# A change to a kernel

A Trainium2 kernel in raw Bass for eight cores. Each change is traced through the code before it is run; then its result is given, and at the end why.

## The inputs

From the reference program:

~~~python
D_MODEL = 2048
BATCH = 1
SEQ = 256
DEPTH = 1
D_MIX = D_MODEL
D_CONV = D_MIX // 2
CONV_GROUPS = 16
CONV_WIDTH = 3
D_MLSTM = D_MIX - D_CONV
MLSTM_HEADS = 4
MLSTM_HEAD_DIM = D_MLSTM // MLSTM_HEADS
MLSTM_CHUNK = 64
N_KEYS = 128
N_EXPERTS = N_KEYS * N_KEYS
PEER_HEADS = 8
PEER_TOPK = 16
D_KEY = 256
PEER_BLOCK = 128
EPS = 1e-6
D_IN_PROJ = 3 * D_CONV + 4 * D_MLSTM + 2 * MLSTM_HEADS
kernel_name = "hymba_conv_mlstm_peer_layer"
_drawn_inputs = setup_inputs
def setup_inputs(seed: int = 0) -> dict:
    key = jax.random.key(seed)
    ks = jax.random.split(key, 16)
    f32 = jnp.float32
    nrm = lambda k, shape, s: jax.random.normal(k, shape, f32) * s
    x = jax.random.normal(ks[0], (BATCH, SEQ, D_MODEL), f32)
    norm_mix_g = 1.0 + nrm(ks[1], (DEPTH, D_MODEL), 0.02)
    w_in = nrm(ks[2], (DEPTH, D_MODEL, D_IN_PROJ), D_MODEL ** -0.5)
    b_igate = nrm(ks[3], (DEPTH, MLSTM_HEADS), 0.1)
    b_fgate = jnp.linspace(3.0, 6.0, MLSTM_HEADS, dtype=f32)[None, :] + nrm(ks[4], (DEPTH, MLSTM_HEADS), 0.1)
    conv_w = nrm(ks[5], (DEPTH, CONV_WIDTH, D_CONV), CONV_WIDTH ** -0.5)
    mlstm_norm_g = 1.0 + nrm(ks[6], (DEPTH, D_MLSTM), 0.02)
    w_out = nrm(ks[7], (DEPTH, D_MIX, D_MODEL), D_MIX ** -0.5)
    norm_ffn_g = 1.0 + nrm(ks[8], (DEPTH, D_MODEL), 0.02)
    w_query = nrm(ks[9], (DEPTH, D_MODEL, PEER_HEADS * D_KEY), D_MODEL ** -0.5)
    sub_keys_1 = nrm(ks[10], (DEPTH, N_KEYS, D_KEY // 2), (D_KEY // 2) ** -0.5)
    sub_keys_2 = nrm(ks[11], (DEPTH, N_KEYS, D_KEY // 2), (D_KEY // 2) ** -0.5)
    expert_u = nrm(ks[12], (DEPTH, N_EXPERTS, D_MODEL), D_MODEL ** -0.5)
    expert_v = nrm(ks[13], (DEPTH, N_EXPERTS, D_MODEL), PEER_HEADS ** -0.5)
    norm_final_g = 1.0 + nrm(ks[14], (D_MODEL,), 0.02)
    return {"x": x, "norm_mix_g": norm_mix_g, "w_in": w_in, "b_igate": b_igate,
            "b_fgate": b_fgate, "conv_w": conv_w, "mlstm_norm_g": mlstm_norm_g,
            "w_out": w_out, "norm_ffn_g": norm_ffn_g, "w_query": w_query,
            "sub_keys_1": sub_keys_1, "sub_keys_2": sub_keys_2, "expert_u": expert_u,
            "expert_v": expert_v, "norm_final_g": norm_final_g}
def setup_inputs(seed=0):
    import zlib
    import numpy as np
    out = dict(_drawn_inputs(seed))
    spreads = {}
    factors = {'b_igate': 200.0, 'mlstm_norm_g': 11.384, 'norm_final_g': 21.516, 'norm_ffn_g': 11.915}
    for name, (base, spread) in spreads.items():
        noise = np.random.default_rng([zlib.crc32(name.encode()), seed]).standard_normal(out[name].shape)
        drawn = base * np.exp(spread * noise) if base else spread * noise
        out[name] = __import__('jax').numpy.asarray(drawn.astype(out[name].dtype))
    for name, factor in factors.items():
        out[name] = (out[name] * factor).astype(out[name].dtype)
    return out
~~~

## The kernel

This version passes the check below. Parts that the changes do not touch are left out, as marked.

~~~python
from contextlib import ExitStack
import concourse.bass as bass
from concourse import mybir
ALU = mybir.AluOpType
ACT = mybir.ActivationFunctionType
AX_X = mybir.AxisListType.X
F32 = mybir.dt.float32
U32 = mybir.dt.uint32
P = 128
CORES = 8
EPS = 1e-6
LOWEST = -3.4028234663852886e38
FAR = 1e30
EXP_FLOOR = -200.0
T, D = 256, 2048
OWN = T // CORES
C = D // P
UC = C // 2
NH, DH = 4, 256
DC, DM = 1024, 1024
NK, DK = 128, 128
PH, TOPK = 8, 16
HALF = TOPK // 2
BLOCK = D // 4
UW = 2048
MATRICES = (("q", 8), ("k", 8), ("cx", 8), ("cc", 8), ("v", 8), ("cb", 8), ("o", 8), ("out", 16),
            ("query0", 8), ("query1", 8))
FIRST = {}
WEIGHT_TILES = 0
for _name, _n in MATRICES:
    FIRST[_name] = WEIGHT_TILES
    WEIGHT_TILES += _n
SLOTS = 16
SHARES = 4
NAMED_BANKS = ((4, 7, 6, 4), (4, 5, 6, 7))
SPREAD_BANKS = (5, 7)
SMALL = {}
SMALL_W = 0
# ... lines 39 to 42 left out
def hybrid_layer(nc, x, small, gains, weights, expert_u, expert_v, out):
    with ExitStack() as ctx:
        def sb(name, shape, dt=F32):
            return ctx.enter_context(nc.sbuf_tensor(name, shape, dt))
        def sem(name):
            return ctx.enter_context(nc.semaphore(name))
# ... lines 49 to 51 left out
        work = sb("work", [P, 2 * D])
        gate_w = work[:, :].rearrange("p (g k m) -> p g k m", g=2, m=P)
        G = work[:, 0:D]
        GT = work[:, D:2 * D].rearrange("p (k m) -> p k m", m=P)
# ... lines 56 to 61 left out
        place = sb("place", [P, T])
        part = lambda name: smalls[:, SMALL[name]]
        same_token, iota16 = part("same_token"), place[:, 0:TOPK]
# ... lines 65 to 69 left out
        Z, E, LF, F_SUM, A, ONES, VALID = (rows[:, i, :] for i in range(7))
        SEEN_BIAS = rows[:, 3, :]
# ... lines 72 to 75 left out
        mixT = sb("mixT", [P, C, OWN])
        x1, xn2, u_nat = G[:, 0:BLOCK], G[:, BLOCK:2 * BLOCK], G[:, 3 * BLOCK:4 * BLOCK]
        xn2T = G[:, 2 * BLOCK:3 * BLOCK].rearrange("p (c m) -> p c m", m=P)
# ... lines 79 to 85 left out
        X_SQ, X_MS, X_ROOT, X_INV, X_TMP = (col(2 * i, 2) for i in range(5))
        M_MAX, F_OWN, M_T, LIMIT, NQ, DEN = (col(10 + i) for i in range(6))
        SQ, MS, ROOT, INV, TMP, WARM, EPS_COL, TOKEN_AHEAD = (col(16 + i) for i in range(8))
        area = x_nat[:, :, :].rearrange("p a d -> p (a d)")
        taken = [0]
        def after_window(words):
            taken[0] += words
            assert taken[0] <= 2 * D
            return area[:, taken[0] - words:taken[0]]
        pairs = lambda n: after_window(2 * n).rearrange("p (s n) -> p s n", s=2)
# ... lines 96 to 100 left out
        match = after_window(2 * TOPK * TOPK).rearrange("p (s k a) -> p s k a", s=2, a=TOPK)
        idx_f = pairs(TOPK)
        gate, dots, acts = pairs(TOPK), pairs(TOPK), pairs(TOPK)
        total = after_window(2)
        spread = after_window(2 * TOPK * OWN).rearrange("p (g k t) -> p g k t", g=2, t=OWN)
        idx, v_idx = sb("idx", [P, 2, TOPK], U32), sb("v_idx", [P, 2, TOPK], U32)
        unused = after_window(TOPK)
        own_spot, count = after_window(TOPK), after_window(TOPK * OWN)
        used = after_window(TOPK)
        nonzero = match.rearrange("p s k a -> p (s k a)").rearrange("p (k t) -> p k t", t=OWN)
        per_share = lambda: after_window(SHARES * TOPK).rearrange("p (r k) -> p r k", k=TOPK)
        four = lambda n: after_window(n * SHARES).rearrange("p (i r) -> p i r", r=SHARES)
        spot_i, spot_f, key, top_key = after_window(TOPK).bitcast(U32), after_window(TOPK), after_window(TOPK), after_window(HALF)
        share_key, share_i, share_acts, share = four(1), four(3).bitcast(U32), per_share(), four(1)
        alone, share_f, same_key = ([after_window(TOPK) for _ in range(3)], [four(3) for _ in range(3)],
                                    [per_share() for _ in range(3)])
        turned = sxT[:, :, :].rearrange("p k m -> p (k m)")
        named = (turned, work[:, D - TOPK:2 * D - TOPK])
        own_names, named_or_own = work[:, 2 * D - TOPK:2 * D], work[:, D - TOPK:2 * D]
        to_column = [t.rearrange("p (r n) -> p r n", r=SHARES) for t in (turned, work[:, D:2 * D], turned)]
        to_row = [rows[:, 2 * i:2 * i + 2, :].rearrange("p a t -> p (a t)").rearrange("p (r m) -> p r m", m=P)
                  for i in range(3)]
        products = [xnT[:, i * UC:(i + 1) * UC, :].rearrange("p k t -> p (k t)") for i in range(2)]
        ps = ctx.enter_context(nc.psum_tensor("ps", [P, 8, 512], F32))
        flat = ps[:, :, :].rearrange("p b n -> p (b n)")
# ... lines 126 to 157 left out
        s_done, s_copied, soft_in, soft_out, idx_ready, acts_ready, v_idx_ready, spread_ready = (
            sem("s_done"), sem("s_copied"), sem("soft_in"), sem("soft_out"), sem("idx_ready"), sem("acts_ready"),
            sem("v_idx_ready"), sem("spread_ready"))
        idx_named, names_copied, shares_found, routes_ready, shares_ready, main_ready, mixed = (
            sem("idx_named"), sem("names_copied"), sem("shares_found"), sem("routes_ready"), sem("shares_ready"),
            sem("main_ready"), sem("mixed"))
        spots_known = sem("spots_known")
        y_sum_done, y_root_done, out_ready = (
            sem("y_sum_done"), sem("y_root_done"), sem("out_ready"))
        def slot(n):
            return n % SLOTS
        def wait_landed(eng, n):
            if n < WEIGHT_TILES:
                eng.wait_ge(landed[slot(n)], 16 * (n // SLOTS + 1))
            else:
                eng.wait_ge(gathered[slot(n)], 16 * ((n - WEIGHT_TILES) // SLOTS + 1))
        def u_tile(g, k):
            return WEIGHT_TILES + TOPK * g + k
        def v_tile(g, k):
            return u_tile(g, k) + 2 * TOPK
        def last_of(name):
            return FIRST[name] + dict(MATRICES)[name]
        def free_slot(eng, n):
            before = n - SLOTS
            if before < 0:
                return
            if before < WEIGHT_TILES:
                eng.wait_ge(tile_used, before + 1)
                return
            m = before - WEIGHT_TILES
            if m < 2 * TOPK:
                eng.wait_ge(dotted, m + 1)
            else:
                eng.wait_ge(summed, m - 2 * TOPK + 1)
        with nc.Block() as block:
            @block.sync
            def _(sp):
                for a in range(2):
                    sp.dma_start(x_nat[:, a, :], x[a * P:(a + 1) * P, :]).then_inc(x_landed[a], 16)
                for n in range(WEIGHT_TILES):
                    free_slot(sp, n)
                    sp.dma_start(ring[:, slot(n), :], weights[n]).then_inc(landed[slot(n)], 16)
                sp.wait_ge(out_ready, 1)
                sp.dma_start(out[:, 0:T], x1[:, 0:T]).then_inc(out_stored, 16)
                sp.wait_ge(out_stored, 16)
                sp.wait_ge(rest_stored, 16)
            @block.gpsimd
            def _(pool):
                pool.memset(ident, 0.0).then_inc(constants, 1)
                pool.iota(place[:, :], [[1, T]], base=0, channel_multiplier=0,
                          allow_small_or_imprecise_dtypes=True).then_inc(constants, 1)
                pool.wait_ge(constants, 2)
                pool.affine_select(out=ident, in_=ident, compare_op=ALU.not_equal, fill=1.0, base=0,
                                   pattern=[[-1, P]], channel_multiplier=1).then_inc(constants, 1)
                pool.wait_ge(small_landed, 16)
                for g in range(2):
                    src = part("gate_w").rearrange("p (k n) -> p k n", k=C)[:, :, g * NH:(g + 1) * NH]
                    nc.gpsimd.tensor_copy(gate_w[:, g, :, :].rearrange("p k (h t) -> p k h t", h=NH),
                                          src.unsqueeze(3).broadcast_to([P, C, NH, OWN])).then_inc(gate_w_ready, 1)
                pool.wait_ge(sx_done, 4)
                pool.iota(own_spot, [[P, TOPK]], base=P, channel_multiplier=1,
                          allow_small_or_imprecise_dtypes=True).then_inc(spots_known, 1)
                pool.iota(count, [[1, TOPK * OWN]], base=0, channel_multiplier=0,
                          allow_small_or_imprecise_dtypes=True).then_inc(spots_known, 1)
                def routes(i):
                    pool.wait_ge(shares_found, i + 1)
                    pool.wait_ge(spots_known, 2)
                    for r in range(SHARES):
                        last = nc.gpsimd.tensor_scalar(to_row[i][:, r, :], place[:, 0:P], share_f[i][:, 1, r:r + 1], None, ALU.is_equal)
                    last.then_inc(routes_ready, 1)
                    for r in range(SHARES):
                        last = nc.gpsimd.tensor_scalar(to_column[i][:, r, :], count, share_f[i][:, 2, r:r + 1], None, ALU.is_equal)
                    last.then_inc(routes_ready, 1)
                for g in range(2):
                    for k in range(TOPK):
                        if g == 1 and k == HALF:
                            routes(1)
                        if k % HALF == 0:
                            pool.wait_ge(idx_ready, 2 * g + k // HALF + 1)
                        n = u_tile(g, k)
                        free_slot(pool, n)
                        pool.indirect_dma_start(
                            ring[:, slot(n), :], None, expert_u,
                            bass.IndirectOffsetOnAxis(ap=idx[:, g, k:k + 1], axis=0))\
                            .then_inc(gathered[slot(n)], 16)
                    if g == 1:
                        pool.wait_ge(mixed, 1)
                    routes(2 * g)
                for g in range(2):
                    pool.wait_ge(v_idx_ready, g + 1)
                    for k in range(TOPK):
                        n = v_tile(g, k)
                        free_slot(pool, n)
                        pool.indirect_dma_start(
                            ring[:, slot(n), :], None, expert_v,
                            bass.IndirectOffsetOnAxis(ap=v_idx[:, g, k:k + 1], axis=0),
                            bounds_check=NK * NK - 1, oob_is_err=False).then_inc(gathered[slot(n)], 16)
            @block.tensor
            def _(pe):
                def weight_tile(n):
                    wait_landed(pe, n)
                    return ring[:, slot(n), :]
                def project(name, lhs, groups, bank, after=None):
                    rows_of, width = P // groups, 1024 // groups
                    for i in range(8):
                        w = weight_tile(FIRST[name] + i)
                        for kk in range(2):
                            k = 2 * i + kk
                            for g in range(groups):
                                last = nc.tensor.matmul(
                                    ps[g * rows_of:(g + 1) * rows_of, bank, 0:width], lhs(k, g),
                                    w[:, kk * 1024 + g * width:kk * 1024 + (g + 1) * width],
                                    start=k == 0, stop=k == C - 1)
                        last.then_inc(tile_used, 1)
                        if after is not None and i in after:
                            after[i]()
                own = lambda k, g: xnT[:, k, T - OWN:T]
                own_and_before = lambda k, g: xnT[:, k, T - 64:T]
                pe.wait_ge(constants, 3)
# ... lines 277 to 307 left out
                def turn_G(j):
                    pe.wait_ge(G_copied, j + 1)
                    if j >= 2:
                        pe.wait_ge(GT_ready, j - 1)
                    for c in range(4):
                        last = nc.tensor.transpose(ps[:, 2 + j % 2, c * P:(c + 1) * P],
                                                   G[:, j * BLOCK + c * P:j * BLOCK + (c + 1) * P], ident)
                    last.then_inc(G_turned, 1)
# ... lines 316 to 374 left out
                for bank in (5, 7):
                    nc.tensor.matmul(ps[:, bank, 0:1], same_token, SQ, start=True, stop=True).then_inc(sum_done, 1)
                pe.wait_ge(xn2_ready, 1)
                for c in range(4):
# ... lines 379 to 383 left out
                last.then_inc(rep_done, 1)
                def name_quarter(g, i):
                    pe.wait_ge(idx_ready, 2 * g + i // 2 + 1)
                    bank = NAMED_BANKS[g][i]
                    for k in range(4):
                        last = nc.tensor.matmul(ps[:, bank, k * P:(k + 1) * P],
                                                idx_f[:, g, 4 * i + k:4 * i + k + 1].broadcast_to([P, P]), ident,
                                                start=True, stop=True)
                    last.then_inc(idx_named, 1)
                def name_first_half():
                    pe.wait_ge(s_copied, 1)
                    name_quarter(0, 0)
                    name_quarter(0, 1)
                def name_second_half():
                    name_quarter(0, 2)
                    pe.wait_ge(names_copied, 1)
                    name_quarter(0, 3)
                pe.wait_ge(xn2T_ready, 1)
                for g in range(2):
                    project(f"query{g}", lambda k, h: xn2T[:, k % 4, k // 4 * OWN:(k // 4 + 1) * OWN], NH, 4 + g,
                            after=({}, {4: name_first_half, 5: name_second_half})[g])
                    pe.wait_ge(q_copied, g + 2)
                    for c in range(2):
                        last = nc.tensor.transpose(ps[:, 4 + g, T + c * P:T + (c + 1) * P],
# ... lines 408 to 411 left out
                        last = nc.tensor.matmul(ps[:, 7 - g, s * NK:(s + 1) * NK], qT[:, s, :], keys[:, s, :],
                                                start=True, stop=True)
                    last.then_inc(s_done, 1)
                pe.wait_ge(names_copied, 4)
                pe.wait_ge(s_copied, 2)
                for i in range(4):
                    name_quarter(1, i)
                pe.wait_ge(names_copied, 5)
                nc.tensor.matmul(ps[:, 4, :], ident, x1, start=True, stop=False, skip_group_check=True)
                def main_part(g, start, stop):
                    pe.wait_ge(main_ready, g + 1)
                    return nc.tensor.matmul(ps[:, SPREAD_BANKS[g], :], ident,
                                            spread[:, g, :, :].rearrange("p k t -> p (k t)"), start=start, stop=stop,
                                            skip_group_check=True)
                def shared_part(i, start, stop):
                    pe.wait_ge(shares_ready, i + 1)
                    for r in range(SHARES):
                        last = nc.tensor.matmul(ps[:, SPREAD_BANKS[(i + 1) // 2], :], to_row[i][:, r, :], to_column[i][:, r, :],
                                                start=start and r == 0, stop=stop and r == SHARES - 1,
                                                skip_group_check=True)
                    return last
                pe.wait_ge(names_copied, 8)
                main_part(0, True, False)
                shared_part(0, False, True).then_inc(mixed, 1)
                shared_part(1, True, False)
                for g in range(2):
                    pe.wait_ge(spread_ready, g + 1)
                    for k in range(TOPK):
                        if g == 0 and k == 4:
                            shared_part(2, False, False)
                            main_part(1, False, True).then_inc(mixed, 1)
                        v = weight_tile(v_tile(g, k))
                        for b in range(4):
# ... lines 445 to 449 left out
                for bank in (5, 7):
                    nc.tensor.matmul(ps[:, bank, 0:1], same_token, SQ, start=True, stop=True).then_inc(y_sum_done, 1)
            @block.scalar
            def _(act):
# ... lines 454 to 501 left out
                act.wait_ge(tile_used, last_of("cb"))
                nc.scalar.activation(cb_sb, ps[:, 1, 0:T], ACT.Copy).then_inc(cb_copied, 1)
                act.wait_ge(tile_used, last_of("o"))
                nc.scalar.activation(sig_o, ps[:, 3, 0:DH], ACT.Sigmoid).then_inc(o_ready, 1)
# ... lines 506 to 508 left out
                nc.scalar.activation(xn2, x1, ACT.Square, accum_out=SQ).then_inc(squared, 1)
                act.wait_ge(sum_done, 1)
                nc.scalar.activation(ROOT, ps[:, 5, 0:1], ACT.Sqrt, scale=1.0 / D, bias=EPS_COL).then_inc(root_done, 1)
                for g in range(2):
                    act.wait_ge(tile_used, last_of(f"query{g}"))
                    nc.scalar.activation(q_sb[:, :], ps[:, 4 + g, 0:T], ACT.Copy).then_inc(q_copied, 1)
                    act.wait_ge(s_done, g + 1)
                    nc.scalar.activation(scores[:, :, :].rearrange("p s n -> p (s n)"), ps[:, 7 - g, 0:2 * NK], ACT.Copy)\
                        .then_inc(s_copied, 1)
                    act.wait_ge(soft_in, g + 1)
                    nc.scalar.activation(gate[:, g, :], gate[:, g, :], ACT.Exp).then_inc(soft_out, 1)
                    for i in range(4):
                        act.wait_ge(idx_named, 4 * g + i + 1)
                        nc.scalar.activation(named[g][:, i * BLOCK:(i + 1) * BLOCK], ps[:, NAMED_BANKS[g][i], :], ACT.Copy)\
                            .then_inc(names_copied, 1)
                for g in range(2):
                    act.wait_ge(dotted, TOPK * (g + 1))
                    nc.scalar.activation(acts[:, g, :], dots[:, g, :], ACT.Gelu).then_inc(acts_ready, 1)
                    act.wait_ge(mixed, g + 1)
                    nc.scalar.activation(spread[:, g, :, :].rearrange("p k t -> p (k t)"), ps[:, SPREAD_BANKS[g], :], ACT.Copy)\
                        .then_inc(spread_ready, 1)
                nc.scalar.activation(WARM, WARM, ACT.Sqrt)
                act.wait_ge(summed, 2 * TOPK)
                nc.scalar.activation(xn2, ps[:, 4, :], ACT.Square, accum_out=SQ).then_inc(squared, 1)
                act.wait_ge(y_sum_done, 1)
                nc.scalar.activation(ROOT, ps[:, 5, 0:1], ACT.Sqrt, scale=1.0 / D, bias=EPS_COL).then_inc(y_root_done, 1)
                act.wait_ge(out_ready, 2)
                act.dma_start(out[:, T:], x1[:, T:]).then_inc(rest_stored, 16)
            @block.vector
            def _(dve):
                steps = [0]
                def chain(ins):
                    steps[0] += 1
                    ins.then_inc(dve_step, 1)
                    dve.wait_ge(dve_step, steps[0])
                def inverse_root(ms, root, inv, tmp):
                    chain(nc.vector.reciprocal(inv, root))
                    chain(nc.vector.scalar_tensor_tensor(out=tmp, in0=inv, scalar=-0.5, in1=inv, op0=ALU.mult, op1=ALU.mult))
                    chain(nc.vector.tensor_tensor(tmp, tmp, ms, ALU.mult))
                    chain(nc.vector.scalar_tensor_tensor(out=inv, in0=tmp, scalar=1.5, in1=inv, op0=ALU.add, op1=ALU.mult))
# ... lines 549 to 612 left out
                def tap(w, dst):
                    return nc.vector.tensor_tensor(dst, uT[:, :, 30 + w:30 + w + OWN],
                                                   taps[:, w, :].unsqueeze(2).broadcast_to([P, 8, OWN]), ALU.mult)
# ... lines 616 to 639 left out
                def inverse_root_of_mean(summed_up, rooted):
                    dve.wait_ge(summed_up, 2)
                    chain(nc.vector.tensor_scalar(MS, ps[:, 7, 0:1], 1.0 / D, EPS, ALU.mult, ALU.add))
                    dve.wait_ge(rooted, 1)
                    chain(nc.vector.reciprocal(INV, ROOT))
                    chain(nc.vector.scalar_tensor_tensor(out=TMP, in0=INV, scalar=MS, in1=INV, op0=ALU.mult, op1=ALU.mult))
                    chain(nc.vector.tensor_scalar(TMP, TMP, -0.5, 1.5, ALU.mult, ALU.add))
# ... lines 647 to 655 left out
                def top8(groups):
                    for src, values, places, _ in groups:
                        last = nc.vector.max(values[:, 0:HALF], src)
                    chain(last)
                    for src, values, places, _ in groups:
                        last = nc.vector.max_index(places[:, 0:HALF], values[:, 0:HALF], src)
                    return last
                def next8(groups):
                    for src, values, _, spare in groups:
                        last = nc.vector.match_replace(spare, values[:, 0:HALF], src, LOWEST)
                    chain(last)
                    for _, values, _, spare in groups:
                        last = nc.vector.max(values[:, HALF:], spare)
                    chain(last)
                    for _, values, places, spare in groups:
                        last = nc.vector.max_index(places[:, HALF:], values[:, HALF:], spare)
                    return last
# ... lines 673 to 686 left out
                def query_turned(g):
                    dve.wait_ge(q_turned, g + 2)
                    nc.vector.tensor_copy(qT[:, :, :].rearrange("p c m -> p (c m)"), ps[:, 4 + g, T:2 * T])\
                        .then_inc(qT_ready, 1)
                def choose(g):
                    dve.wait_ge(s_copied, g + 1)
                    by_key = [(scores[:, s, :], top_v[:, s, :], top_i[:, s, :], left[:, s, 0:NK]) for s in range(2)]
                    chain(top8(by_key))
                    chain(next8(by_key))
                    chain(nc.vector.tensor_tensor(cand.rearrange("p (a b) -> p a b", b=TOPK),
                                                  top_v[:, 0, :].unsqueeze(2).broadcast_to([P, TOPK, TOPK]),
                                                  top_v[:, 1, :].unsqueeze(1).broadcast_to([P, TOPK, TOPK]), ALU.add))
                    nc.vector.tensor_copy(top_f, top_i)
                    by_pair = [(cand, best_v, best_i, left[:, 0, :])]
                    chain(top8(by_pair))
                    experts_of(g, 0)
                    chain(next8(by_pair))
                    experts_of(g, 1)
                    nc.vector.tensor_scalar(gate[:, g, :], best_v[:, :], best_v[:, 0:1], None, ALU.subtract)\
                        .then_inc(soft_in, 1)
                    dve.wait_ge(soft_out, g + 1)
                    chain(nc.vector.tensor_reduce(total[:, g:g + 1], gate[:, g, :], AX_X, ALU.add))
                    chain(nc.vector.reciprocal(total[:, g:g + 1], total[:, g:g + 1]))
                    chain(nc.vector.tensor_scalar(gate[:, g, :], gate[:, g, :], total[:, g:g + 1], None, ALU.mult))
                def dot(g, k):
                    n = u_tile(g, k)
                    done = TOPK * g + k
                    if done >= 2:
                        dve.wait_ge(dotted, done - 1)
                    wait_landed(dve, n)
                    u = ring[:, slot(n), :]
                    nc.vector.scalar_tensor_tensor(out=products[k % 2], in0=u, scalar=1.0, in1=x_rep, op0=ALU.mult, op1=ALU.mult,
                                                   accum_out=dots[:, g, k:k + 1]).then_inc(dotted, 1)
                def find_shares(i):
                    dve.wait_ge(names_copied, (4, 8, 8)[i])
                    table = (named[0], named_or_own, named[1])[i]
                    for half in (slice(0, HALF), slice(HALF, TOPK)):
                        last = nc.vector.max_index(spot_i[:, half], idx_f[:, i // 2, half], table)
                    chain(last)
                    chain(nc.vector.tensor_scalar(spot_f, spot_i, float(P), None, ALU.add))
                    if i != 1:
                        dve.wait_ge(spots_known, 1)
                        chain(nc.vector.tensor_tensor(key, spot_f, own_spot, ALU.not_equal))
                        chain(nc.vector.tensor_tensor(key, key, spot_f, ALU.mult))
                    else:
                        chain(nc.vector.scalar_tensor_tensor(out=key, in0=spot_f, scalar=float(P + TOPK * P),
                                                             in1=spot_f, op0=ALU.is_lt, op1=ALU.mult))
                        chain(nc.vector.tensor_tensor(key, key, alone[0], ALU.mult))
                    chain(nc.vector.max(top_key, key))
                    chain(nc.vector.tensor_scalar(share_key[:, 0, :], top_key[:, 0:SHARES], 0.5, None, ALU.max))
                    nc.vector.tensor_scalar(alone[i], key, share_key[:, 0, SHARES - 1:SHARES], None, ALU.is_lt)
                    nc.vector.tensor_tensor(same_key[i], key.unsqueeze(1).broadcast_to([P, SHARES, TOPK]),
                                            share_key[:, 0, :].unsqueeze(2).broadcast_to([P, SHARES, TOPK]), ALU.is_equal)
                    chain(nc.vector.tensor_copy(share_i[:, 2, :], share_key[:, 0, :]))
                    nc.vector.tensor_scalar(share_i[:, 0, :], share_i[:, 2, :], 7, None, ALU.logical_shift_right)
                    chain(nc.vector.tensor_scalar(share_i[:, 1, :], share_i[:, 2, :], P - 1, None, ALU.bitwise_and))
                    chain(nc.vector.tensor_copy(share_f[i][:, 0:2, :], share_i[:, 0:2, :]))
                    nc.vector.tensor_scalar(share_f[i][:, 2, :], share_f[i][:, 0, :], float(OWN), TOKEN_AHEAD, ALU.mult, ALU.add)\
                        .then_inc(shares_found, 1)
                def give_shares(i):
                    chain(nc.vector.tensor_tensor(share_acts, same_key[i],
                                                  acts[:, i // 2, :].unsqueeze(1).broadcast_to([P, SHARES, TOPK]), ALU.mult))
                    chain(nc.vector.tensor_reduce(share[:, 0, :], share_acts, AX_X, ALU.add))
                    dve.wait_ge(routes_ready, 2 * (i + 1))
                    nc.vector.tensor_tensor(to_row[i], to_row[i], share[:, 0, :].unsqueeze(2).broadcast_to([P, SHARES, P]),
                                            ALU.mult).then_inc(shares_ready, 1)
                def weigh(g):
                    dve.wait_ge(acts_ready, g + 1)
                    chain(nc.vector.tensor_tensor(acts[:, g, :], acts[:, g, :], gate[:, g, :], ALU.mult))
                    lists = ((0, 1), (2,))[g]
                    for i in lists:
                        give_shares(i)
                    for i in lists:
                        chain(nc.vector.tensor_tensor(acts[:, g, :], acts[:, g, :], alone[i], ALU.mult))
                    nc.vector.tensor_tensor(spread[:, g, :, :], acts[:, g, :].unsqueeze(2).broadcast_to([P, TOPK, OWN]),
                                            same_token[:, 0:OWN].unsqueeze(1).broadcast_to([P, TOPK, OWN]), ALU.mult)\
                        .then_inc(main_ready, 1)
                def pick_rows(g):
                    dve.wait_ge(spread_ready, g + 1)
                    chain(nc.vector.tensor_scalar(nonzero, spread[:, g, :, :], 0.0, None, ALU.not_equal))
                    chain(nc.vector.tensor_reduce(used, nonzero, AX_X, ALU.max))
                    chain(nc.vector.tensor_scalar(unused, used, 0.0, float(NK * NK), ALU.is_equal, ALU.mult))
                    nc.vector.tensor_tensor(v_idx[:, g, :], unused, idx[:, g, :], ALU.add).then_inc(v_idx_ready, 1)
                query_turned(0)
                choose(0)
                nc.vector.tensor_copy(own_names, idx_f[:, 0, :])
                chain(nc.vector.scalar_tensor_tensor(out=cand[:, 0:OWN], in0=place[:, 0:OWN], scalar=-float(OWN),
                                                     in1=same_token[:, 0:OWN], op0=ALU.add, op1=ALU.mult))
                chain(nc.vector.tensor_reduce(TOKEN_AHEAD, cand[:, 0:OWN], AX_X, ALU.add))
                find_shares(0)
                query_turned(1)
                choose(1)
                dve.wait_ge(rep_done, 1)
                for k in range(4):
                    dot(0, k)
                find_shares(1)
                find_shares(2)
                for k in range(4, TOPK):
                    dot(0, k)
                dot(1, 0)
                weigh(0)
                dot(1, 1)
                dot(1, 2)
                pick_rows(0)
                for k in range(3, TOPK):
                    dot(1, k)
                weigh(1)
                pick_rows(1)
                dve.wait_ge(squared, 2)
                chain(nc.vector.tensor_tensor(x1, ps[:, 4, :], g_final[:, :], ALU.mult))
                inverse_root_of_mean(y_sum_done, y_root_done)
                for half in (slice(0, T), slice(T, 2 * T)):
                    nc.vector.tensor_scalar(x1[:, half], x1[:, half], INV, TMP, ALU.mult, ALU.mult).then_inc(out_ready, 1)
def build_program():
    nc = bass.Bass("TRN2", target_bir_lowering=False)
    dram = lambda name, shape, kind="ExternalInput": nc.dram_tensor(name, shape, F32, kind=kind).ap()
    hybrid_layer(nc, dram("x_window", (T, D)), dram("small", (P, SMALL_W)), dram("gains", (4, 2 * BLOCK + P)),
                 dram("weights", (WEIGHT_TILES, P, UW)), dram("expert_u", (NK * NK, D)), dram("expert_v", (NK * NK, D)),
                 dram("out", (P, BLOCK), "ExternalOutput"))
    return nc
# ... lines 807 to 812 left out
    def two_chunks(w):
        return w.reshape(8, 2, P, 1024).transpose(0, 2, 1, 3).reshape(8, P, UW)
# ... lines 815 to 848 left out
~~~

## The check

Each version is built for the chip and then run in the instruction-level simulator with its race detector on. The run must end, and the outputs must be finite and agree with the reference within bounds. A version can fail by a data race, a semaphore race, a deadlock, NaN or inf, wrong values, a read of memory that it has not written, or a refusal by the build. The simulator fills memory that was never written with NaN and refuses most reads of bytes that still belong to an earlier tile.

## Change 1, to the kernel above

~~~diff
--- before.py
+++ after.py
@@ -32,7 +32,8 @@
     WEIGHT_TILES += _n
 SLOTS = 16
 SHARES = 4
-NAMED_BANKS = ((4, 7, 6, 4), (4, 5, 6, 7))
+NAMED_BANKS = (4, 7, 5, 6)
+COUNT_BANK = 6
 SPREAD_BANKS = (5, 7)
 SMALL = {}
 SMALL_W = 0
@@ -104,10 +105,9 @@
         total = after_window(2)
         spread = after_window(2 * TOPK * OWN).rearrange("p (g k t) -> p g k t", g=2, t=OWN)
         idx, v_idx = sb("idx", [P, 2, TOPK], U32), sb("v_idx", [P, 2, TOPK], U32)
-        unused = after_window(TOPK)
+        unused, sharers, kept = after_window(TOPK), after_window(TOPK), after_window(TOPK)
         own_spot, count = after_window(TOPK), after_window(TOPK * OWN)
-        used = after_window(TOPK)
-        nonzero = match.rearrange("p s k a -> p (s k a)").rearrange("p (k t) -> p k t", t=OWN)
+        beyond = pairs(TOPK)
         per_share = lambda: after_window(SHARES * TOPK).rearrange("p (r k) -> p r k", k=TOPK)
         four = lambda n: after_window(n * SHARES).rearrange("p (i r) -> p i r", r=SHARES)
         spot_i, spot_f, key, top_key = after_window(TOPK).bitcast(U32), after_window(TOPK), after_window(TOPK), after_window(HALF)
@@ -161,7 +161,8 @@
         idx_named, names_copied, shares_found, routes_ready, shares_ready, main_ready, mixed = (
             sem("idx_named"), sem("names_copied"), sem("shares_found"), sem("routes_ready"), sem("shares_ready"),
             sem("main_ready"), sem("mixed"))
-        spots_known = sem("spots_known")
+        spots_known, counted, beyond_ready, apart_ready = (
+            sem("spots_known"), sem("counted"), sem("beyond_ready"), sem("apart_ready"))
         y_sum_done, y_root_done, out_ready = (
             sem("y_sum_done"), sem("y_root_done"), sem("out_ready"))
         def slot(n):
@@ -219,19 +220,9 @@
                           allow_small_or_imprecise_dtypes=True).then_inc(spots_known, 1)
                 pool.iota(count, [[1, TOPK * OWN]], base=0, channel_multiplier=0,
                           allow_small_or_imprecise_dtypes=True).then_inc(spots_known, 1)
-                def routes(i):
-                    pool.wait_ge(shares_found, i + 1)
-                    pool.wait_ge(spots_known, 2)
-                    for r in range(SHARES):
-                        last = nc.gpsimd.tensor_scalar(to_row[i][:, r, :], place[:, 0:P], share_f[i][:, 1, r:r + 1], None, ALU.is_equal)
-                    last.then_inc(routes_ready, 1)
-                    for r in range(SHARES):
-                        last = nc.gpsimd.tensor_scalar(to_column[i][:, r, :], count, share_f[i][:, 2, r:r + 1], None, ALU.is_equal)
-                    last.then_inc(routes_ready, 1)
+                wait_landed(pool, FIRST["query1"] + 5)
                 for g in range(2):
                     for k in range(TOPK):
-                        if g == 1 and k == HALF:
-                            routes(1)
                         if k % HALF == 0:
                             pool.wait_ge(idx_ready, 2 * g + k // HALF + 1)
                         n = u_tile(g, k)
@@ -240,9 +231,6 @@
                             ring[:, slot(n), :], None, expert_u,
                             bass.IndirectOffsetOnAxis(ap=idx[:, g, k:k + 1], axis=0))\
                             .then_inc(gathered[slot(n)], 16)
-                    if g == 1:
-                        pool.wait_ge(mixed, 1)
-                    routes(2 * g)
                 for g in range(2):
                     pool.wait_ge(v_idx_ready, g + 1)
                     for k in range(TOPK):
@@ -257,7 +245,7 @@
                 def weight_tile(n):
                     wait_landed(pe, n)
                     return ring[:, slot(n), :]
-                def project(name, lhs, groups, bank, after=None):
+                def project(name, lhs, groups, bank):
                     rows_of, width = P // groups, 1024 // groups
                     for i in range(8):
                         w = weight_tile(FIRST[name] + i)
@@ -269,8 +257,6 @@
                                     w[:, kk * 1024 + g * width:kk * 1024 + (g + 1) * width],
                                     start=k == 0, stop=k == C - 1)
                         last.then_inc(tile_used, 1)
-                        if after is not None and i in after:
-                            after[i]()
                 own = lambda k, g: xnT[:, k, T - OWN:T]
                 own_and_before = lambda k, g: xnT[:, k, T - 64:T]
                 pe.wait_ge(constants, 3)
@@ -384,24 +370,16 @@
                 last.then_inc(rep_done, 1)
                 def name_quarter(g, i):
                     pe.wait_ge(idx_ready, 2 * g + i // 2 + 1)
-                    bank = NAMED_BANKS[g][i]
+                    if g == 1:
+                        pe.wait_ge(names_copied, i + 1)
                     for k in range(4):
-                        last = nc.tensor.matmul(ps[:, bank, k * P:(k + 1) * P],
+                        last = nc.tensor.matmul(ps[:, NAMED_BANKS[i], k * P:(k + 1) * P],
                                                 idx_f[:, g, 4 * i + k:4 * i + k + 1].broadcast_to([P, P]), ident,
                                                 start=True, stop=True)
                     last.then_inc(idx_named, 1)
-                def name_first_half():
-                    pe.wait_ge(s_copied, 1)
-                    name_quarter(0, 0)
-                    name_quarter(0, 1)
-                def name_second_half():
-                    name_quarter(0, 2)
-                    pe.wait_ge(names_copied, 1)
-                    name_quarter(0, 3)
                 pe.wait_ge(xn2T_ready, 1)
                 for g in range(2):
-                    project(f"query{g}", lambda k, h: xn2T[:, k % 4, k // 4 * OWN:(k // 4 + 1) * OWN], NH, 4 + g,
-                            after=({}, {4: name_first_half, 5: name_second_half})[g])
+                    project(f"query{g}", lambda k, h: xn2T[:, k % 4, k // 4 * OWN:(k // 4 + 1) * OWN], NH, 4 + g)
                     pe.wait_ge(q_copied, g + 2)
                     for c in range(2):
                         last = nc.tensor.transpose(ps[:, 4 + g, T + c * P:T + (c + 1) * P],
@@ -412,10 +390,10 @@
                         last = nc.tensor.matmul(ps[:, 7 - g, s * NK:(s + 1) * NK], qT[:, s, :], keys[:, s, :],
                                                 start=True, stop=True)
                     last.then_inc(s_done, 1)
-                pe.wait_ge(names_copied, 4)
                 pe.wait_ge(s_copied, 2)
-                for i in range(4):
-                    name_quarter(1, i)
+                for g in range(2):
+                    for i in range(4):
+                        name_quarter(g, i)
                 pe.wait_ge(names_copied, 5)
                 nc.tensor.matmul(ps[:, 4, :], ident, x1, start=True, stop=False, skip_group_check=True)
                 def main_part(g, start, stop):
@@ -430,14 +408,25 @@
                                                 start=start and r == 0, stop=stop and r == SHARES - 1,
                                                 skip_group_check=True)
                     return last
+                def count_sharers(i, start, stop):
+                    pe.wait_ge(routes_ready, i + 1)
+                    for r in range(SHARES):
+                        last = nc.tensor.matmul(ps[:, COUNT_BANK, :], to_row[i][:, r, :], to_column[i][:, r, :],
+                                                start=start and r == 0, stop=stop and r == SHARES - 1,
+                                                skip_group_check=True)
+                    last.then_inc(counted, 1)
                 pe.wait_ge(names_copied, 8)
+                count_sharers(0, True, True)
+                pe.wait_ge(beyond_ready, 1)
+                count_sharers(1, True, False)
                 main_part(0, True, False)
                 shared_part(0, False, True).then_inc(mixed, 1)
                 shared_part(1, True, False)
+                count_sharers(2, False, True)
                 for g in range(2):
                     pe.wait_ge(spread_ready, g + 1)
                     for k in range(TOPK):
-                        if g == 0 and k == 4:
+                        if g == 0 and k == HALF:
                             shared_part(2, False, False)
                             main_part(1, False, True).then_inc(mixed, 1)
                         v = weight_tile(v_tile(g, k))
@@ -509,24 +498,44 @@
                 nc.scalar.activation(xn2, x1, ACT.Square, accum_out=SQ).then_inc(squared, 1)
                 act.wait_ge(sum_done, 1)
                 nc.scalar.activation(ROOT, ps[:, 5, 0:1], ACT.Sqrt, scale=1.0 / D, bias=EPS_COL).then_inc(root_done, 1)
+                def copy_names(g):
+                    for i in range(4):
+                        act.wait_ge(idx_named, 4 * g + i + 1)
+                        nc.scalar.activation(named[g][:, i * BLOCK:(i + 1) * BLOCK], ps[:, NAMED_BANKS[i], :], ACT.Copy)\
+                            .then_inc(names_copied, 1)
+                def routes(i):
+                    act.wait_ge(shares_found, i + 1)
+                    act.wait_ge(spots_known, 2)
+                    for r in range(SHARES):
+                        nc.scalar.activation(to_row[i][:, r, :], place[:, 0:P], ACT.Abs,
+                                             bias=share_f[i][:, 1, r:r + 1]).then_inc(apart_ready, 1)
+                        nc.scalar.activation(to_column[i][:, r, :], count, ACT.Abs,
+                                             bias=share_f[i][:, 2, r:r + 1]).then_inc(apart_ready, 1)
+                    act.wait_ge(apart_ready, 2 * SHARES * (i + 1))
+                    nc.scalar.activation(to_row[i], to_row[i], ACT.Relu, scale=-1.0, bias=ONES[:, 0:1])
+                    nc.scalar.activation(to_column[i], to_column[i], ACT.Relu, scale=-1.0, bias=ONES[:, 0:1])\
+                        .then_inc(routes_ready, 1)
                 for g in range(2):
                     act.wait_ge(tile_used, last_of(f"query{g}"))
                     nc.scalar.activation(q_sb[:, :], ps[:, 4 + g, 0:T], ACT.Copy).then_inc(q_copied, 1)
                     act.wait_ge(s_done, g + 1)
                     nc.scalar.activation(scores[:, :, :].rearrange("p s n -> p (s n)"), ps[:, 7 - g, 0:2 * NK], ACT.Copy)\
                         .then_inc(s_copied, 1)
+                    if g == 1:
+                        copy_names(0)
                     act.wait_ge(soft_in, g + 1)
                     nc.scalar.activation(gate[:, g, :], gate[:, g, :], ACT.Exp).then_inc(soft_out, 1)
-                    for i in range(4):
-                        act.wait_ge(idx_named, 4 * g + i + 1)
-                        nc.scalar.activation(named[g][:, i * BLOCK:(i + 1) * BLOCK], ps[:, NAMED_BANKS[g][i], :], ACT.Copy)\
-                            .then_inc(names_copied, 1)
+                copy_names(1)
+                routes(0)
+                routes(1)
                 for g in range(2):
                     act.wait_ge(dotted, TOPK * (g + 1))
                     nc.scalar.activation(acts[:, g, :], dots[:, g, :], ACT.Gelu).then_inc(acts_ready, 1)
                     act.wait_ge(mixed, g + 1)
                     nc.scalar.activation(spread[:, g, :, :].rearrange("p k t -> p (k t)"), ps[:, SPREAD_BANKS[g], :], ACT.Copy)\
                         .then_inc(spread_ready, 1)
+                    if g == 0:
+                        routes(2)
                 nc.scalar.activation(WARM, WARM, ACT.Sqrt)
                 act.wait_ge(summed, 2 * TOPK)
                 nc.scalar.activation(xn2, ps[:, 4, :], ACT.Square, accum_out=SQ).then_inc(squared, 1)
@@ -740,58 +749,67 @@
                     chain(nc.vector.tensor_copy(share_i[:, 2, :], share_key[:, 0, :]))
                     nc.vector.tensor_scalar(share_i[:, 0, :], share_i[:, 2, :], 7, None, ALU.logical_shift_right)
                     chain(nc.vector.tensor_scalar(share_i[:, 1, :], share_i[:, 2, :], P - 1, None, ALU.bitwise_and))
-                    chain(nc.vector.tensor_copy(share_f[i][:, 0:2, :], share_i[:, 0:2, :]))
-                    nc.vector.tensor_scalar(share_f[i][:, 2, :], share_f[i][:, 0, :], float(OWN), TOKEN_AHEAD, ALU.mult, ALU.add)\
+                    chain(nc.vector.tensor_scalar(share_f[i][:, 0:2, :], share_i[:, 0:2, :], -1.0, None, ALU.mult))
+                    nc.vector.tensor_scalar(share_f[i][:, 2, :], share_f[i][:, 0, :], float(OWN), TOKEN_AHEAD, ALU.mult, ALU.subtract)\
                         .then_inc(shares_found, 1)
                 def give_shares(i):
                     chain(nc.vector.tensor_tensor(share_acts, same_key[i],
                                                   acts[:, i // 2, :].unsqueeze(1).broadcast_to([P, SHARES, TOPK]), ALU.mult))
                     chain(nc.vector.tensor_reduce(share[:, 0, :], share_acts, AX_X, ALU.add))
-                    dve.wait_ge(routes_ready, 2 * (i + 1))
+                    dve.wait_ge(counted, i + 1)
                     nc.vector.tensor_tensor(to_row[i], to_row[i], share[:, 0, :].unsqueeze(2).broadcast_to([P, SHARES, P]),
                                             ALU.mult).then_inc(shares_ready, 1)
+                def look_beyond(g):
+                    dve.wait_ge(counted, (1, 3)[g])
+                    chain(nc.vector.tensor_reduce(sharers, ps[:, COUNT_BANK, :].rearrange("p (k t) -> p k t", t=OWN), AX_X, ALU.max))
+                    nc.vector.tensor_scalar(beyond[:, g, :], sharers, 0.0, float(NK * NK), ALU.is_equal, ALU.mult)\
+                        .then_inc(beyond_ready, 1)
                 def weigh(g):
+                    lists = ((0, 1), (2,))[g]
                     dve.wait_ge(acts_ready, g + 1)
                     chain(nc.vector.tensor_tensor(acts[:, g, :], acts[:, g, :], gate[:, g, :], ALU.mult))
-                    lists = ((0, 1), (2,))[g]
+                    of = acts[:, g, :]
+                    for i in lists:
+                        chain(nc.vector.tensor_tensor(kept, of, alone[i], ALU.mult))
+                        of = kept
+                    chain(nc.vector.scalar_tensor_tensor(out=unused, in0=kept, scalar=0.0, in1=beyond[:, g, :],
+                                                         op0=ALU.is_equal, op1=ALU.mult))
+                    nc.vector.tensor_tensor(v_idx[:, g, :], unused, idx[:, g, :], ALU.add).then_inc(v_idx_ready, 1)
+                    nc.vector.tensor_tensor(spread[:, g, :, :], kept.unsqueeze(2).broadcast_to([P, TOPK, OWN]),
+                                            same_token[:, 0:OWN].unsqueeze(1).broadcast_to([P, TOPK, OWN]), ALU.mult)\
+                        .then_inc(main_ready, 1)
                     for i in lists:
                         give_shares(i)
-                    for i in lists:
-                        chain(nc.vector.tensor_tensor(acts[:, g, :], acts[:, g, :], alone[i], ALU.mult))
-                    nc.vector.tensor_tensor(spread[:, g, :, :], acts[:, g, :].unsqueeze(2).broadcast_to([P, TOPK, OWN]),
-                                            same_token[:, 0:OWN].unsqueeze(1).broadcast_to([P, TOPK, OWN]), ALU.mult)\
-                        .then_inc(main_ready, 1)
-                def pick_rows(g):
-                    dve.wait_ge(spread_ready, g + 1)
-                    chain(nc.vector.tensor_scalar(nonzero, spread[:, g, :, :], 0.0, None, ALU.not_equal))
-                    chain(nc.vector.tensor_reduce(used, nonzero, AX_X, ALU.max))
-                    chain(nc.vector.tensor_scalar(unused, used, 0.0, float(NK * NK), ALU.is_equal, ALU.mult))
-                    nc.vector.tensor_tensor(v_idx[:, g, :], unused, idx[:, g, :], ALU.add).then_inc(v_idx_ready, 1)
                 query_turned(0)
                 choose(0)
                 nc.vector.tensor_copy(own_names, idx_f[:, 0, :])
                 chain(nc.vector.scalar_tensor_tensor(out=cand[:, 0:OWN], in0=place[:, 0:OWN], scalar=-float(OWN),
                                                      in1=same_token[:, 0:OWN], op0=ALU.add, op1=ALU.mult))
                 chain(nc.vector.tensor_reduce(TOKEN_AHEAD, cand[:, 0:OWN], AX_X, ALU.add))
-                find_shares(0)
                 query_turned(1)
                 choose(1)
                 dve.wait_ge(rep_done, 1)
-                for k in range(4):
+                dot(0, 0)
+                find_shares(0)
+                dot(0, 1)
+                dot(0, 2)
+                find_shares(1)
+                for k in range(3, 7):
                     dot(0, k)
-                find_shares(1)
                 find_shares(2)
-                for k in range(4, TOPK):
+                for k in range(7, 12):
+                    dot(0, k)
+                look_beyond(0)
+                for k in range(12, TOPK):
                     dot(0, k)
                 dot(1, 0)
                 weigh(0)
-                dot(1, 1)
-                dot(1, 2)
-                pick_rows(0)
-                for k in range(3, TOPK):
+                for k in range(1, 12):
+                    dot(1, k)
+                look_beyond(1)
+                for k in range(12, TOPK):
                     dot(1, k)
                 weigh(1)
-                pick_rows(1)
                 dve.wait_ge(squared, 2)
                 chain(nc.vector.tensor_tensor(x1, ps[:, 4, :], g_final[:, :], ALU.mult))
                 inverse_root_of_mean(y_sum_done, y_root_done)
~~~

### Trace

1. The hunks in order.
- Constants: `NAMED_BANKS` becomes one row (4, 7, 5, 6), and `COUNT_BANK = 6` is new.
- Window buffers: `sharers`, `kept` and `beyond` are added; `used` and `nonzero` go.
- Semaphores: `counted`, `beyond_ready` and `apart_ready` are added.
- Pool: `routes` and its calls go, with `wait_ge(mixed, 1)`; one `wait_landed` on query1 tile 5 comes in.
- PE: the `after` hooks go; all eight naming quarters follow both queries; `count_sharers` accumulates in bank 6; `shared_part(2)` moves to k == 8.
- ACT: `copy_names` and `routes` are added, the latter using Abs then Relu with bias `ONES[:, 0:1]`.
- DVE: `share_f` is negated, `look_beyond` replaces `pick_rows`, `weigh` is reordered, and the dots and `find_shares` calls are interleaved differently.

2. Naming banks. Quarters 0 to 3 of g = 0 use banks 4, 7, 5, 6. They follow `pe.wait_ge(s_copied, 2)`, after which the score banks 7 and 6 have been read. Bank 5 held query1 and its turned copy; the s_done matmuls needed qT, made from that turned copy, so s_copied 2 covers it. For g = 1, quarter i waits `names_copied >= i + 1`, so each bank has been copied before reuse. The x1 matmul on bank 4 waits names_copied 5, the copy of g = 1's quarter 0. These banks are ordered.

3. Counting bank. `pe.wait_ge(names_copied, 8)` precedes `count_sharers(0)`, so bank 6 is free of names. `count_sharers(1, True, False)` overwrites bank 6 only after `beyond_ready` 1, which the last read in `look_beyond(0)` precedes. `count_sharers(2, False, True)` adds, with only banks 5 and 7 opened in between, and first_mm there clears other banks only. `look_beyond(1)` waits `counted` 3. This use closes.

4. Deadlock question. DVE: `look_beyond(0)` needs counted 1, needing routes_ready 1 from ACT, needing shares_found 1 after `dot(0, 0)`. PE then waits beyond_ready 1, given after `dot(0, 11)`. `weigh(0)` gives v_idx_ready 1 and main_ready 1, then `give_shares(0)` and, on counted 2, `give_shares(1)`. PE reaches mixed 1; ACT copies spread 0 and runs `routes(2)`; `count_sharers(2)` makes counted 3, which `look_beyond(1)` needs. At k == 8 PE waits shares_ready 3 from `weigh(1)`, whose dots need u gathers the pool issues before any v gather. Every wait has a producer that does not depend on it.

5. Sign arithmetic of the routes. `share_f` rows 0 and 1 are -a and -row; row 2 is -32a - TOKEN_AHEAD. `Abs(place - row)` followed by `Relu(1 - .)` gives 1 at an exact match and 0 elsewhere for integers. With the floored key 0.5, a = 0 and the column is TOKEN_AHEAD, which is token - 32 and negative; count starts at 0, so nothing matches. The intended arithmetic is right provided the bias is 1.

6. Is the bias still 1? `ONES` is `rows[:, 5, :]`, and `to_row[i]` is `rows[:, 2 * i:2 * i + 2, :]`. For i = 0 that is rows 0 and 1, for i = 1 rows 2 and 3, for i = 2 rows 4 and 5. With T = 256 and four shares of 128 words, share r = 2 of `to_row[2]` starts at row 5, column 0. So `routes(2)`'s Abs with r = 2 writes over `ONES[:, 0:1]` with |0 - row|. The wait on apart_ready 24 then guarantees that the Relu reads that value rather than 1. The result is Relu(row - distance), a wrong routing for list 2. Further, the first Relu writes `to_row[2]`, containing that very word, and the second Relu reads it as its bias with no wait between the two ACT instructions. The Trainium skill's VectorE page reports that a ScalarE accumulator output used as the next op's `scale` operand is read stale without a semaphore; here too nothing orders the pair.

7. `to_column` storage, the other moved writer. `to_column` is (turned, `work[:, D:2 * D]`, turned), and `named` is (turned, `work[:, D - TOPK:2 * D - TOPK]`). For i = 0, `routes(0)` writes `turned` after shares_found 1, and `find_shares(0)`, the sole reader of `named[0]`, has chained its max_index before that. Ordered.

8. For i = 1: `routes(1)` on ACT waits `shares_found >= 2` and `spots_known >= 2`, then writes `to_column[1]`, words 2048 to 4095 of `work`. Who still needs those words? `find_shares(2)` takes `table = (named[0], named_or_own, named[1])[2]`, words 2032 to 4079 of `work`. The DVE order is now `find_shares(1)`, dots 3 to 6, `find_shares(2)`. shares_found reaches 2 at the end of `find_shares(1)`, so ACT is released while the table of list 2 has still to be read.

9. Could another wait hold ACT back? Before `routes(1)` ACT runs `copy_names(1)` and `routes(0)`, both already satisfied by then; inside it, apart_ready 16 is ACT's own count. Nothing there depends on `find_shares(2)`. Could a wait hold DVE? `find_shares(2)` waits names_copied 8, issued before `routes(1)`, and the dots wait `dotted` and `gathered`; the pool's gathers wait on `dotted`, `idx_ready` and landed weights, never on routes_ready. So the ACT write of words 2048 to 4079 and the DVE read of the same words have no order in either direction.

10. What protected this before: the pool's `routes(1)` stood at g == 1, k == 8, after the gather of u_tile(1, 7), whose free_slot waits dotted 8. Dots 4 onward then followed `find_shares(2)`, so dotted 8 implied the read was over. The moved block lost that wait.

11. Remaining places. `to_column[2]` overwrites `turned` after mixed 1, where PE's reads of list 0 have ended: ordered. `v_idx` is written before gathers that wait v_idx_ready, and `kept` is written before its readers by chained steps. Window growth is 64 words for `sharers`, `kept` and `beyond` less 16 for `used`, and an assertion bounds it; some allocations are left out, so the total is not formed.

12. Weighing. The unordered write and read of `work` in steps 8 and 9 exists on every schedule and is met during the early dots of g = 0. The overwritten ONES column of step 6 comes later, with another unordered pair and wrong routing values. With a race detector on, the forecast is a data race between ACT's `routes(1)` and DVE's `find_shares(2)`; wrong values rank second.

Verdict before the run: it fails with a data race (chance of passing: 3 in 100).

### Result

The version failed with a data race.

~~~text
RaceCondition: Single-core race (core 0)
READ(work) without proper synchronization with prior op WRITE(work) which is Activation instruction #70, but this READ is only synchronized with Activation instructions through #50.
Prior Instruction I-1671 : ACT Activation out=[dt.float32@work_set+2048:[[4096, 128], [1, 2048]]] in=[dt.float32@work_set+2048:[[4096, 128], [1, 2048]], dt.float32@rows_set+1280:[[1792, 128], [1, 1]], -1, 0] func=ActivationFunctionType.Relu  update:S[routes_ready]++1
Current Instruction I-2068 : DVE MaxIndex out=[dt.uint32@x_nat_set+3522:[[4096, 128], [1, 8]]] in=[dt.float32@x_nat_set+1776:[[4096, 128], [1, 8]], dt.float32@work_set+2032:[[4096, 128], [1, 2048]]] 
~~~

## Trying a fix

Step 8 found it, step 9 closing the escapes: Activation's Relu I-1671 writes `work` from 2048, while DVE's MaxIndex I-2068 reads 2032 to 4079. `routes(1)` needs `find_shares(2)` finished, hence `shares_found` 3. Step 6's overwritten `ONES` also needs an untouched 1: `place[:, 1:2]`.

~~~diff
--- before.py
+++ after.py
@@ -505,5 +505,5 @@
                             .then_inc(names_copied, 1)
                 def routes(i):
-                    act.wait_ge(shares_found, i + 1)
+                    act.wait_ge(shares_found, (1, 3, 3)[i])
                     act.wait_ge(spots_known, 2)
                     for r in range(SHARES):
@@ -513,6 +513,6 @@
                                              bias=share_f[i][:, 2, r:r + 1]).then_inc(apart_ready, 1)
                     act.wait_ge(apart_ready, 2 * SHARES * (i + 1))
-                    nc.scalar.activation(to_row[i], to_row[i], ACT.Relu, scale=-1.0, bias=ONES[:, 0:1])
-                    nc.scalar.activation(to_column[i], to_column[i], ACT.Relu, scale=-1.0, bias=ONES[:, 0:1])\
+                    nc.scalar.activation(to_row[i], to_row[i], ACT.Relu, scale=-1.0, bias=place[:, 1:2])
+                    nc.scalar.activation(to_column[i], to_column[i], ACT.Relu, scale=-1.0, bias=place[:, 1:2])\
                         .then_inc(routes_ready, 1)
                 for g in range(2):
~~~

The third `shares_found` increment follows the chained table reads of lists 1 and 2. `find_shares(2)` and the dots before it need neither `routes_ready` 2 nor the Gelu, and `counted` 1 needs only `routes(0)`, so no cycle appears. The iota leaves exactly 1 in column 1 of `place` on every partition, ordered by `spots_known`. No space is added. Conflicts in left-out lines remain the main risk, and a small one. Chance of passing: 87 in 100.

The patched version passed the check.

The run confirms that the patched version is free of reported races and that its outputs are within bounds; it was not run on a chip. The wait cures the race, and the bias from `place` takes the constant out of scratch that is overwritten. The two hunks passed together, so neither is proven alone. ACT gives up building the routes of list 1 while `find_shares(2)` and the dots before it run. No further printed place needs mending.

## Why change 1 failed

The deciding rule is that of the Trainium skill's architecture page: engines run independently, and unsynchronized access to the same memory is a real hazard. Before the change Pool's place in the gather order supplied the missing order, through `free_slot`'s wait for `dotted` 8. The second fault's rule is that a constant operand must keep its value until its last read. A chip could be harmed: the lookup could search route values instead of names (not run).

The trace in hindsight. The race was reached by the true cause. Steps 8 to 10 decided it, and they hold: a semaphore count that released ACT one list too early, and a guard lost with the move. Step 9 leaves `tile_used` out of the gathers' waits (`free_slot` for g = 0), but that count does not depend on `routes_ready` either.

Step 6's second fault also holds on recount: share 2 of `to_row[2]` begins at word 256 of rows 4 and 5, the first word of `ONES`. The bias at `rows_set+1280` (5 × 256) confirms where `ONES` lies. The wrong values of the old bias were not run separately. The failing result left steps 2 to 5 and 7 unsettled; the patched version's pass is consistent with them.

To carry over. When a block that overwrites shared scratch moves to another engine, find which wait on the old engine implied that the last reader of those words was done, and check that a wait on the new engine implies it too. Check also that a newly read constant column is not overwritten, by the block itself or by others, before its last read.
